# A change to a kernel

A Trainium2 kernel in Tile for eight cores. Each change is traced through the code before it is run; then its result is given, and at the end why.

## The inputs

From the reference program:

~~~python
D_MODEL = 1024
BATCH = 1
SEQ = 512
DEPTH = 1
N_MIXERS = 2
MEM_LEN = 256
D_FF = 2752
LN_EPS = 1e-5
ALPHA = (2 * DEPTH) ** 0.25
BETA_INIT = (8 * DEPTH) ** -0.25
GDN_HEADS = 6
GDN_DK = 128
GDN_DV = 128
GDN_W = GDN_HEADS * GDN_DV
GDN_CONV = 4
GDN_CHUNK = 64
DSA_HEADS = 12
DSA_DH = 64
DSA_W = DSA_HEADS * DSA_DH
DSA_KV_RANK = 256
IDX_HEADS = 8
IDX_DIM = 64
TOPK_MAX = 256
Q_BLOCK = 128
MEM_HEADS = 4
MEM_DH = 64
MEM_W = MEM_HEADS * MEM_DH
GDN_IN = 4 * GDN_W + 2 * GDN_HEADS + MEM_W
DSA_IN = DSA_W + DSA_KV_RANK + IDX_HEADS * IDX_DIM + IDX_DIM + IDX_HEADS + MEM_W
MIX_OUT = GDN_W + MEM_W
kernel_name = "hybrid_gdn_dsa_macaron_deepnorm"
~~~

The reference program's inputs, by name, type and shape, before any split over the cores:

~~~text
x: bfloat16 [1, 512, 1024]
mem: bfloat16 [1, 256, 1024]
l0_ffn1_w_in: bfloat16 [1024, 5504]
l0_ffn1_w_out: bfloat16 [2752, 1024]
l0_ln1_g: bfloat16 [1024]
l0_ln1_b: bfloat16 [1024]
l0_w_in: bfloat16 [1024, 3340]
l0_conv_w: bfloat16 [4, 2304]
l0_a_log: bfloat16 [6]
l0_dt_bias: bfloat16 [6]
l0_onorm_g: bfloat16 [128]
l0_w_mem_kv: bfloat16 [1024, 512]
l0_w_o: bfloat16 [1024, 1024]
l0_ln2_g: bfloat16 [1024]
l0_ln2_b: bfloat16 [1024]
l0_ffn2_w_in: bfloat16 [1024, 5504]
l0_ffn2_w_out: bfloat16 [2752, 1024]
l0_ln3_g: bfloat16 [1024]
l0_ln3_b: bfloat16 [1024]
l1_ffn1_w_in: bfloat16 [1024, 5504]
l1_ffn1_w_out: bfloat16 [2752, 1024]
l1_ln1_g: bfloat16 [1024]
l1_ln1_b: bfloat16 [1024]
l1_w_in: bfloat16 [1024, 1864]
l1_kv_norm_g: bfloat16 [256]
l1_w_uk: bfloat16 [12, 64, 256]
l1_w_uv: bfloat16 [12, 256, 64]
l1_kidx_ln_g: bfloat16 [64]
l1_kidx_ln_b: bfloat16 [64]
l1_w_mem_kv: bfloat16 [1024, 512]
l1_w_o: bfloat16 [1024, 1024]
l1_ln2_g: bfloat16 [1024]
l1_ln2_b: bfloat16 [1024]
l1_ffn2_w_in: bfloat16 [1024, 5504]
l1_ffn2_w_out: bfloat16 [2752, 1024]
l1_ln3_g: bfloat16 [1024]
l1_ln3_b: bfloat16 [1024]
~~~

## The kernel

This version passes the check below. Parts that the changes do not touch are left out, as marked.

~~~python
import numpy as np
import ml_dtypes
from concourse import mybir, bass
from concourse.libnrt import PhysicalAddress, get_dma_mask_from_physical, logical_to_physical_core_id
from concourse.kernels.custom_comms.operand import DstId, remote_transfer
ALPHA = 2.0 ** 0.25
G = [list(range(8))]
F32 = mybir.dt.float32
BF = mybir.dt.bfloat16
ACT = mybir.ActivationFunctionType
OP = mybir.AluOpType
AX = mybir.AxisListType
ET_ = mybir.EngineType
ALL = ("core_a", "core_b", "hbm")
FF = 344
KTS = [(0, 128), (128, 128), (256, 88)]
NLVL = 7
NENG = 8
KORD = [(b, h) for b in range(4) for h in range(2)]
def input_shard_spec():
    return {
        "l0_ffn1_w_out": (ALL, None),
        "l0_ffn2_w_out": (ALL, None),
    }
def _consts():
# ... lines 26 to 29 left out
    for lv in range(NLVL):
        b = 1 << lv
        j, i = p[:, None], p[None, :]
        lm.append(((j // (2 * b) == i // (2 * b)) & ((j // b) % 2 == 0) & ((i // b) % 2 == 1)).astype(np.float32))
    sel = np.zeros((128, 4, 64), np.float32)
    for c in range(4):
# ... lines 36 to 45 left out
    cf = np.concatenate([pm, pm4], axis=1).astype(np.float32)
    return cb, cf
def kernel(tc, ins, outs):
    nc = tc.nc
# ... lines 50 to 54 left out
    with tc.sbuf_pool(name="w", bufs=1) as wp, tc.sbuf_pool(name="s", bufs=1) as sp, \
            tc.psum_pool(name="pa", bufs=8) as pa, \
            tc.manual_schedule(engines={ET_.PE, ET_.Activation, ET_.DVE}):
        def A(shape=(128, 512), dt=F32, name="a"):
            return pa.tile(list(shape), dt, name=name, tag="a")
        def B(shape=(128, 512), dt=F32, name="b"):
            return pa.tile(list(shape), dt, name=name, tag="a")
        mm = nc.tensor.matmul
        nc.scalar.preload_act_table(ACT.Silu)
        wz = wp.tile([128, 512], BF, name="wz")
        nc.vector.memset(wz[:], 0.0)
        def warm(n):
            w = A(name="warm")
            for i in range(n):
                mm(w[:], lhsT=wz[:, 0:128], rhs=wz[:], start=True, stop=True)
        warm(7)
        cb = wp.tile([128, cb_np.shape[1]], BF, name="cb")
        nc.sync.dma_start(out=cb[:, 0:128], in_=cb_d[:, 0:128])
        x_d = ins["x"][0]
        xs = [sp.tile([128, 1024], BF, name=f"xs{c}", tag=f"xs{c}") for c in range(4)]
# ... lines 75 to 77 left out
        def load_wi(name, split):
            w = wp.tile([128, 8, 2 * FF], BF, name=name)
            src = ins[name].rearrange("(k p) f -> p k f", p=128)
            n = 8 // split
            for s in range(split):
                nc.sync.dma_start(out=w[:, s * n:(s + 1) * n, 0:FF], in_=src[:, s * n:(s + 1) * n, bass.ds(pid * FF, FF)])
                nc.sync.dma_start(out=w[:, s * n:(s + 1) * n, FF:2 * FF], in_=src[:, s * n:(s + 1) * n, bass.ds(pid * FF + 2752, FF)])
            return w
        def load_wo(name):
            w = wp.tile([128, 3, 1024], BF, name=name)
            nc.sync.dma_start(out=w[:, 0:2, :], in_=ins[name][0:256, :].rearrange("(k p) f -> p k f", p=128))
            nc.sync.dma_start(out=w[0:88, 2, :], in_=ins[name][256:344, :])
            return w
        wi1 = load_wi("l0_ffn1_w_in", 2)
        cw_s = sp.tile([12, 128], BF, name="cw_s")
# ... lines 93 to 96 left out
        cf = wp.tile([128, cf_np.shape[1]], F32, name="cf")
# ... lines 98 to 104 left out
        ro = so + 512
        nmask = cb[:, ro + 640:ro + 768]
        aI = [cb[:, ro + 128 + 256 * i:ro + 256 + 256 * i] for i in range(2)]
        aIw = [[cb[:, ro + 128 + 256 * i:ro + 384 + 256 * i], cb[:, ro + 256 * i:ro + 256 + 256 * i]] for i in range(2)]
        pmm, pm4 = [cf[:, 128 * i:128 * (i + 1)] for i in range(2)]
        onesb = wp.tile([128, 1], BF, name="onesb")
        nc.gpsimd.memset(onesb[:], 1.0)
        eps5 = wp.tile([128, 1], F32, name="eps5")
        nc.gpsimd.memset(eps5[:], 1e-5)
        phalf = wp.tile([128, 4], F32, name="phalf")
        nc.gpsimd.memset(phalf[:], 0.5)
        nmask0 = wp.tile([128, 128], BF, name="nmask0")
        nc.gpsimd.tensor_scalar(out=nmask0[:], in0=lmask[0], scalar1=30000.0, scalar2=-30000.0, op0=OP.mult, op1=OP.add)
        epsq = wp.tile([128, 1], F32, name="epsq")
        nc.gpsimd.memset(epsq[:], 1e-6 * 128e-5)
        xres = sp.tile([128, 512], BF, name="xres")
        for h in range(2):
            nc.sync.dma_start(out=xres[h * 64:(h + 1) * 64, :], in_=x_d[bass.ds(pid * 64, 64), h * 512:(h + 1) * 512])
        def load_ln(i, hold):
            g = wp.tile([128, 2, 256], BF, name=f"ln{i}")
            hold(g[:, :, 0:1])
            for j, nm in enumerate(("g", "b")):
                d = ins[f"l0_ln{i}_{nm}"]
                for q in range(4):
                    nc.sync.dma_start(out=g[q * 32:(q + 1) * 32, j, :], in_=d[q * 256:(q + 1) * 256].unsqueeze(0).to_broadcast([32, 256]))
            return g
        lnr_s = sp.tile([32, 128], BF, name="lnr_s")
        for i, nm in enumerate(("ln1_g", "ln1_b", "ln2_g", "ln2_b")):
            nc.sync.dma_start(out=lnr_s[i * 8:(i + 1) * 8, :], in_=ins["l0_" + nm].rearrange("(k p) -> k p", p=128))
        mem_s = sp.tile([128, 2, 1024], BF, name="mem_s")
        nc.sync.dma_start(out=mem_s[:], in_=ins["mem"][0].rearrange("(c p) d -> p c d", p=128))
        wkv = wp.tile([128, 8, 512], BF, name="wkv")
        nc.sync.dma_start(out=wkv[:], in_=ins["l0_w_mem_kv"].rearrange("(k p) f -> p k f", p=128))
        win = ins["l0_w_in"].rearrange("(k p) f -> p k f", p=128)
        wba = wp.tile([128, 8, 12], BF, name="wba")
        nc.sync.dma_start(out=wba[:], in_=win[:, :, 3072:3084])
        gp_b = sp.tile([128, 2, 6], BF, name="gp_b")
        nc.sync.dma_start(out=gp_b[:, 0, :], in_=ins["l0_a_log"][:].unsqueeze(0).to_broadcast([128, 6]))
        nc.sync.dma_start(out=gp_b[:, 1, :], in_=ins["l0_dt_bias"][:].unsqueeze(0).to_broadcast([128, 6]))
        wqm = wp.tile([128, 8, 256], BF, name="wqm")
        nc.sync.dma_start(out=wqm[:], in_=win[:, :, 3084:3340])
        wg = wp.tile([128, 4, 8, 128], BF, name="wg")
        def load_wg(m):
            nc.sync.dma_start(out=wg[:, m, :, :], in_=win[:, :, bass.ds(head * 128 + 768 * m, 128)])
        load_wg(1)
        ong_b = sp.tile([128, 1], BF, name="ong_b")
        nc.sync.dma_start(out=ong_b[:], in_=ins["l0_onorm_g"][:].unsqueeze(1))
        xT = sp.tile([128, 8, 512], BF, name="xT")
# ... lines 153 to 158 left out
        def pack_wi(wi, nm, k0, k1, cp):
            for o, c, n in ((0, 256, 64), (64, FF + 256, 64), (128, 320, 24), (160, FF + 320, 24)):
                cp(wrs[nm][:, k0:k1, o:o + n], wi[:, k0:k1, c:c + n])
        def wr_tile(nm):
            wrs[nm] = wp.tile([128, 8, 192], BF, name=f"wr{nm}", tag="wr")
            for o in (152, 184):
                nc.gpsimd.memset(wrs[nm][:, :, o:o + 8], 0.0)
# ... lines 166 to 169 left out
        def ffn_up(rhs, wi, nm):
            wr = wrs[nm]
            hT = sp.tile([128, 3, 512], BF, name=f"hT{nm}", tag="hT")
            ps = [[A(name="g"), A(name="u")] for _ in range(2)]
            pt, pa_mix = A((128, 256), name="gut"), A(name="gu")
            def full(m, j, i):
                k, r = rhs[i]
                mm(ps[m][j][:], lhsT=wi[:, k, j * FF + m * 128:j * FF + m * 128 + 128], rhs=r, start=(i == 0), stop=(i == 7))
            def mix(i):
                k, r = rhs[i]
                mm(pa_mix[:], lhsT=wr[:, k, 0:128], rhs=r, start=(i == 0), stop=(i == 7))
            def tail(i):
                k, r = rhs[i]
                n = r.shape[1] // 2
                for h in range(2):
                    mm(pt[h * 64:(h + 1) * 64, :], lhsT=wr[:, k, 128:192], rhs=r[:, h * n:(h + 1) * n], start=(i == 0), stop=(i == 7))
            def prod(o, g, u, sg):
                nc.scalar.activation(sg, g, ACT.Silu)
                nc.vector.tensor_tensor(out=o, in0=sg, in1=u, op=OP.mult)
# ... lines 189 to 195 left out
            sg = [sp.tile([128, 512], BF, name=f"sg{nm}{m}", tag=f"sg{m}") for m in range(3)]
# ... lines 197 to 203 left out
            sgt = sp.tile([128, 256], BF, name=f"sgt{nm}", tag="sgt")
# ... lines 205 to 209 left out
            for h in range(2):
                sl = slice(h * 256, (h + 1) * 256)
                prod(hT[0:64, 2, sl], pa_mix[0:64, sl], pa_mix[64:128, sl], sg[2][64:128, sl])
            return hT
        def down_pair(hT, wo, rhs, put, first, last):
            ys = [[A(name="y")] for _ in rhs]
# ... lines 216 to 231 left out
        def put2(dst, y, i):
            if len(y) == 2:
                nc.vector.tensor_copy(dst[:, 0:256], y[0][:])
                nc.scalar.copy(dst[:, 256:512], y[1][:])
            elif i == 0:
                nc.vector.tensor_copy(dst, y[0][:])
            else:
                nc.scalar.copy(dst, y[0][:])
        def scatter(cc, recv, send, i):
            return cc.remote_dma_broadcast_einops(recv.rearrange("p c f -> p (c f)"), send.rearrange("p c f -> p (c f)"),
                                                  remote_sem=cc.sems[i], rearrange="R (S t) f -> S (R t) f", sizes={"t": 16})
        sent = []
        def ffn_down(hT, wo, nm):
            ysend = [sp.tile([128, 4, 512], BF, name=f"ysend{nm}{j}", tag=f"ysend{j}") for j in range(2)]
            yrecv = [sp.tile([128, 4, 512], BF, name=f"yrecv{nm}{j}", tag=f"yrecv{j}") for j in range(2)]
            sent.extend(ysend)
            parts = [(0, 0, 4), (1, 0, 2), (1, 2, 4)]
            with tc.collective(replica_groups=G, shared_outs=[y[:] for y in yrecv], sems=3) as cc:
                incs = []
                def send():
                    j, a, b = parts[len(incs)]
                    incs.append(scatter(cc, yrecv[j][:, a:b], ysend[j][:, a:b], len(incs)))
                for j in range(2):
                    rr = lambda p, n, kt, j=j: wo[p:n, kt, :].rearrange("p (h j f) -> p h j f", h=2, j=2)[:, :, j, :]
# ... lines 256 to 259 left out
                for i, (j, a, b) in enumerate(parts):
                    cc.wait_inc(cc.sems[i], incs[i], acquire=[yrecv[j][:, a:b]])
            return yrecv
        def ffn_down_tok(hT, wo, nm):
            ysend = [sp.tile([128, 2, 1024], BF, name=f"ysend{nm}{p}", tag=f"ysend{p}") for p in range(2)]
            yrecv = [sp.tile([128, 2, 1024], BF, name=f"yrecv{nm}{p}", tag=f"yrecv{p}") for p in range(2)]
            parts = [(0, 0, 2), (1, 0, 1), (1, 1, 2)]
            with tc.collective(replica_groups=G, shared_outs=[y[:] for y in yrecv], sems=3) as cc:
                incs = []
                for t in range(4):
# ... lines 270 to 272 left out
                    if t > 0:
                        p, a, b = parts[len(incs)]
                        incs.append(scatter(cc, yrecv[p][:, a:b], ysend[p][:, a:b], len(incs)))
                for i, (p, a, b) in enumerate(parts):
                    cc.wait_inc(cc.sems[i], incs[i], acquire=[yrecv[p][:, a:b]])
            return yrecv
        def residual_tok(snd, p):
            z = A((128, 256), name=f"z{p}")
            for n, (i, b2) in enumerate([(i, b2) for i in range(2) for b2 in range(2)]):
                for q in range(4):
                    mm(z[q * 32:(q + 1) * 32, :], lhsT=snd[q % 2][:, b2, q // 2, p * 32:(p + 1) * 32], rhs=aIw[i][b2], start=(n == 0), stop=False)
            return z
        def sel_tok(z, yrecv, p):
            for c in range(2):
                for q in range(4):
                    mm(z[q * 32:(q + 1) * 32, :], lhsT=sel[c][:, 0:32], rhs=yrecv[p][:, c, q * 256:(q + 1) * 256], start=False, stop=(c == 1))
        def tok_stats(z, nm):
            return tok_rest(tok_bn(z, nm), nm)
        def tok_bn(z, nm):
            st = sp.tile([128, 6], F32, name=f"st{nm}")
            nc.vector.bn_stats(st[:], z[:])
            return st
        def tok_rest(st, nm):
            return tok_fin(tok_aggr(st, nm), nm)
        def tok_aggr(st, nm):
            mv = sp.tile([128, 2], F32, name=f"mv{nm}")
            nc.vector.bn_aggr(mv[:], st[:])
            return mv
        def tok_fin(mv, nm):
            nc.vector.scalar_tensor_tensor(out=mv[:, 1:2], in0=mv[:, 0:1], scalar=mv[:, 0:1], in1=mv[:, 1:2], op0=OP.mult, op1=OP.add)
            pst = B((128, 2), F32, "pst")
            mm(pst[:], lhsT=pm4, rhs=mv[:], start=True, stop=True)
            s = sp.tile([128, 4], F32, name=f"s{nm}")
            nc.vector.tensor_scalar(out=s[:, 1:2], in0=pst[:, 0:1], scalar1=pst[:, 0:1], scalar2=pst[:, 1:2], op0=OP.mult, op1=OP.subtract)
            nc.vector.tensor_copy(s[:, 0:1], pst[:, 0:1])
            nc.scalar.activation(s[:, 2:3], s[:, 1:2], ACT.Ln, scale=-1.0, bias=eps5[:])
            nc.scalar.activation(s[:, 3:4], s[:, 2:3], ACT.Exp, scale=-0.5)
            return s
        def residual_x():
            z = [A((128, 256), name=f"z{j}") for j in range(2)]
            for j in range(2):
                for i in range(2):
                    for h in range(2):
                        mm(z[j][h * 64:(h + 1) * 64, :], lhsT=aI[i][:, h * 64:(h + 1) * 64], rhs=xres[:, j * 256:(j + 1) * 256], start=(i == 0), stop=False)
            return z
        def residual_T(snd):
            z = [A((128, 256), name=f"z{j}") for j in range(2)]
            for j in range(2):
                for n, (i, b2) in enumerate([(i, b2) for i in range(2) for b2 in range(2)]):
                    for h in range(2):
                        mm(z[j][h * 64:(h + 1) * 64, :], lhsT=snd[j][:, b2, h, :], rhs=aIw[i][b2], start=(n == 0), stop=False)
            return z
        def sel_reduce(z, yrecv, j):
            for c in range(4):
                for h in range(2):
                    mm(z[j][h * 64:(h + 1) * 64, :], lhsT=sel[c], rhs=yrecv[j][:, c, h * 256:(h + 1) * 256], start=False, stop=(c == 3))
        def ln_stats(z, nm, between, after=None, pre=None):
            st = sp.tile([128, 2, 6], F32, name=f"st{nm}")
# ... lines 331 to 333 left out
            mv = sp.tile([128, 2], F32, name=f"mv{nm}")
# ... lines 335 to 341 left out
            s = sp.tile([128, 6], F32, name=f"s{nm}")
            nc.vector.tensor_tensor(out=s[:, 1:2], in0=mv[:, 0:1], in1=pst[:, 0:1], op=OP.subtract)
            nc.vector.scalar_tensor_tensor(out=s[:, 2:3], in0=s[:, 1:2], scalar=s[:, 1:2], in1=pst[:, 1:2], op0=OP.mult, op1=OP.add)
            nc.scalar.activation(s[:, 3:4], s[:, 2:3], ACT.Ln, bias=eps5[:])
            nc.scalar.activation(s[:, 4:5], s[:, 3:4], ACT.Exp, scale=-0.5)
            zc = sp.tile([128, 256], F32, name=f"zc{nm}", tag="zc")
            nc.vector.tensor_scalar(out=zc[:], in0=z[0][:], scalar1=pst[:, 0:1], scalar2=None, op0=OP.subtract)
            nc.vector.tensor_scalar(out=s[:, 0:1], in0=pst[:, 0:1], scalar1=-1.0, scalar2=None, op0=OP.mult)
            nc.scalar.mul(s[:, 5:6], s[:, 0:1], s[:, 4:5])
            return s, zc
        def ln_gather(z, szc, gT, nm, mid=None):
            s, zc = szc
            zn = sp.tile([128, 512], BF, name=f"zn{nm}", tag="zn")
            for b in range(2):
                sl = slice(b * 128, b * 128 + 128)
                nc.vector.tensor_scalar(out=zn[:, sl], in0=zc[:, sl], scalar1=s[:, 4:5], scalar2=None, op0=OP.mult)
            nc.scalar.activation(zn[:, 256:512], z[1][:], ACT.Identity, bias=s[:, 5:6], scale=s[:, 4:5])
            snd = [sp.tile([128, 2, 2, 64], BF, name=f"snd{nm}{i}") for i in range(2)]
            rcv = [sp.tile([128, 8, n], BF, name=f"rcv{nm}{i}", tag=f"rcv{i}") for i, n in enumerate((64, 64, 128, 128, 128))]
# ... lines 361 to 366 left out
            for b in range(4):
                k = b
                nc.vector.tensor_scalar(out=snd[b // 2][:, b % 2, 0, :], in0=tp[b][0][:, 0, :], scalar1=gT[:, 0, k:k + 1], scalar2=gT[:, 1, k:k + 1], op0=OP.mult, op1=OP.add)
                k = 4 + b
                nc.scalar.activation(snd[b // 2][:, b % 2, 1, :], tp[b][1][:, 0, :], ACT.Identity, bias=gT[:, 1, k:k + 1], scale=gT[:, 0, k:k + 1])
            return snd, rcv
        def gather(cc, rcv, snd):
            return [bcast(cc, i, rcv[i][:], snd[0][:, 0, i, :] if i < 2 else snd[(i - 1) // 2][:, (i - 1) % 2].rearrange("p h t -> p (h t)")) for i in range(5)]
        def piece(rcv, b, h):
            return rcv[b + 1][:, :, h * 64:(h + 1) * 64] if b else rcv[h][:, :, :]
        def bcast(cc, i, rcv, snd):
            return cc.remote_dma_broadcast_einops(rcv, snd, remote_sem=cc.sems[i], repeat="R p f -> S p R f")
        warm(1)
        hT1 = ffn_up([(k, xT[:, k, :]) for k in range(8)], wi1, 1)
        cwp = B((128, 12), BF, "cwp")
        nc.tensor.transpose(out=cwp[:], in_=cw_s[:], identity=idb[0:12, 0:12])
        cw = sp.tile([128, 12], F32, name="cw")
        nc.vector.tensor_copy(cw[:], cwp[:])
        diag = wp.tile([128, 12, 128], BF, name="diag")
        for i in range(12):
            nc.gpsimd.tensor_scalar(out=diag[:, i, :], in0=idb, scalar1=cw[:, i:i + 1], scalar2=None, op0=OP.mult)
        P1 = [{l: sp.tile([128, 2, 128], BF, name=f"P{g}_{l}") for l in range(1, NLVL)} for g in range(2)]
# ... lines 389 to 391 left out
        qz = sp.tile([128, 2, 128], BF, name="qz")
        nc.gpsimd.memset(qz[:], 0.0)
        raw = [sp.tile([128, 515], BF, name=f"raw{m}") for m in range(3)]
# ... lines 395 to 402 left out
        lnT = sp.tile([128, 4, 8], F32, name="lnT")
        nc.vector.tensor_copy(lnT[:], lnp[:].rearrange("p (a k) -> p a k", a=4))
        negA = sp.tile([128, 6], F32, name="negA")
        dtb = sp.tile([128, 6], F32, name="dtb")
        nc.vector.tensor_copy(dtb[:], gp_b[:, 1, :])
        z1 = residual_x()
        memT = sp.tile([128, 8, 256], BF, name="memT")
        def mem_t(k2):
            t = B((128, 2, 2, 128), BF, "mtp")
            for kk in range(2):
                for c in range(2):
                    nc.tensor.transpose(out=t[:, kk, c, :], in_=mem_s[:, c, (k2 * 2 + kk) * 128:(k2 * 2 + kk + 1) * 128], identity=idb)
            nc.scalar.copy(memT[:, k2 * 2:k2 * 2 + 2, :], t[:].rearrange("p a c t -> p a (c t)"))
        mem_t(0)
        mem_t(1)
# ... lines 418 to 420 left out
        def sel_z1(j):
            if j:
                sel_reduce(z1, yr1, 1)
                mem_t(3)
                nc.scalar.activation(negA[:], gp_b[:, 0, :], ACT.Exp)
        KT = sp.tile([128, 2, 256], BF, name="KT")
        Vm = sp.tile([128, 2, 256], BF, name="Vm")
        pk = A((128, 2, 256), F32, "pk")
        pkv = {}
        def mem_k(m, ks):
            for k in ks:
                mm(pk[:, m, :], lhsT=wkv[:, k, m * 128:(m + 1) * 128], rhs=memT[:, k, :], start=(k == 0), stop=(k == 7))
        def mem_v(mt, ks):
            if ks[0] == 0:
                pkv[mt] = A((128, 256), F32, "pv")
            for k in ks:
                mm(pkv[mt][:], lhsT=memT[:, k, mt * 128:(mt + 1) * 128], rhs=wkv[:, k, 256:512], start=(k == 0), stop=(k == 7))
            if ks[-1] == 7 and mt:
                acopy(Vm[:, mt, :], pkv[mt][:])
        LO, HI = range(4), range(4, 8)
        def after1():
            mem_k(0, HI)
            mem_k(1, LO)
# ... lines 444 to 448 left out
        grc = sp.tile([128, 8, 12], F32, name="grc")
        gsn = sp.tile([128, 2, 6], F32, name="gsn")
        with tc.collective(replica_groups=G, shared_outs=[r[:] for r in rcv1] + [grc[:]], sems=6) as cc:
# ... lines 452 to 455 left out
                    mm(pba[d * 64:(d + 1) * 64, :, :].rearrange("p a s -> p (a s)"), lhsT=snd1[b // 2][:, b % 2, h, :], rhs=wba[:, h * 4 + b, :], start=(i == 0), stop=(i == 7))
            gt = sp.tile([128, 5, 6], F32, name="gt")
            eb, zz, nz, ez, lz = [gt[:, i, :] for i in range(5)]
            nc.scalar.activation(eb, pba[:, 0, :], ACT.Exp, scale=-1.0)
            nc.vector.tensor_tensor(out=zz, in0=pba[:, 1, :], in1=dtb[:], op=OP.add)
            nc.vector.scalar_tensor_tensor(out=nz, in0=zz, scalar=-1.0, in1=zz, op0=OP.mult, op1=OP.min)
            pq = B((128, 2, 64), F32, "pq")
            for m in range(2):
                for i, (b, h) in enumerate(KORD):
                    mm(pq[:, m, :], lhsT=wqm[:, h * 4 + b, m * 128:(m + 1) * 128], rhs=snd1[b // 2][:, b % 2, h, :], start=(i == 0), stop=(i == 7))
            for hh in range(2):
                nc.vector.tensor_copy(qz[hh * 64:(hh + 1) * 64, :, hh * 64:(hh + 1) * 64], pq[hh * 64:(hh + 1) * 64, :, :])
            nc.scalar.activation(ez, nz, ACT.Exp)
            nc.scalar.activation(lz, ez, ACT.Ln, bias=1.0)
            nc.scalar.preload_act_table(ACT.Tanh)
            nc.vector.tensor_scalar(out=gsn[:, 0, :], in0=eb, scalar1=-1.0, scalar2=-1.0, op0=OP.mult, op1=OP.add)
            nc.vector.scalar_tensor_tensor(out=lz, in0=zz, scalar=0.0, in1=lz, op0=OP.max, op1=OP.add)
            nc.vector.scalar_tensor_tensor(out=gsn[:, 1, :], in0=lz, scalar=-1.0, in1=negA[:], op0=OP.mult, op1=OP.mult)
            incs.append(bcast(cc, 5, grc[:], gsn[:].rearrange("p a s -> p (a s)")))
            for i, r in enumerate(rcv1 + [grc]):
                cc.wait_inc(cc.sems[i], incs[i], acquire=[r[:]])
        pk2 = [A((128, 256), name="projk") for _ in range(2)]
        def stepk(ix):
            for i, g in ix:
                b, h = KORD[i]
                mm(pk2[g][:], lhsT=wg[:, 1, h * 4 + b, :], rhs=piece(rcv1, b, h)[:, g * 4:(g + 1) * 4, :], start=(i == 0), stop=(i == 7))
        both = lambda *ks: [(i, g) for i in ks for g in range(2)]
        stepk(both(0, 1))
        mem_v(0, range(4, 6))
        psc = A((128, 2, 256), F32, "psc")
        for m in range(2):
            mm(psc[:, m, :], lhsT=qz[:, m, :], rhs=KT[:, m, :], start=True, stop=True)
        stepk(both(2, 3, 4, 5))
        mem_v(0, range(6, 8))
        stepk([(6, 0), (7, 0), (6, 1), (7, 1)])
        nmx = sp.tile([128, 2], F32, name="nmx")
        nc.vector.tensor_reduce(out=nmx[:], in_=psc[:], axis=AX.X, op=OP.max, negate=True)
        pe_ = sp.tile([128, 2, 256], BF, name="pe_")
        sm = sp.tile([128, 4], F32, name="sm")
        for m in range(2):
            nc.scalar.activation(pe_[:, m, :], psc[:, m, :], ACT.Exp, bias=nmx[:, m:m + 1], accum_out=sm[:, m:m + 1])
        def proj_start(m):
            p = A(name="proj")
            def step(a, n):
                for i in range(a, a + n):
                    b, h = KORD[i]
                    mm(p[:], lhsT=wg[:, m, h * 4 + b, :], rhs=piece(rcv1, b, h), start=(i == 0), stop=(i == 7))
            return p, step
        sil = [sp.tile([128, 512], BF, name=f"sil{m}") for m in range(3)]
        th = [sp.tile([128, 512], F32, name=f"th{m}", tag=f"xs{m}") for m in range(4)]
        qT, kT, vT = sil
        H = lambda t, g: t[:, g * 256:(g + 1) * 256]
        C = lambda t, c: t[:, c * 128:(c + 1) * 128]
        def conv_mm(m, pc, a, n, js=range(4)):
            for j in js:
                mm(pc[:, a:a + n], lhsT=diag[:, j * 3 + m, :], rhs=raw[m][:, j + a:j + a + n], start=(j == 0), stop=(j == 3))
        def silu2(m, pc, a, n):
            nc.scalar.activation(th[m][:, a:a + n], pc[:, a:a + n], ACT.Tanh, scale=0.5)
            nc.vector.scalar_tensor_tensor(out=sil[m][:, a:a + n], in0=th[m][:, a:a + n], scalar=1.0, in1=pc[:, a:a + n], op0=OP.add, op1=OP.mult)
        gsel = sp.tile([128, 2, 4], F32, name="gsel")
        gv = grc[:].rearrange("p (c two) (w s) -> p two w c s", two=2, w=2)
        for hf in range(2):
            nc.vector.tensor_copy(gsel[hf * 64:(hf + 1) * 64].unsqueeze(3), gv[hf * 64:(hf + 1) * 64, hf, :, :, bass.ds(head, 1)])
        nrb, graw = gsel[:, 0, :], gsel[:, 1, :]
        nc.scalar.copy(raw[1][:, 3:259], pk2[0][:])
        nc.scalar.copy(Vm[:, 0, :], pkv[0][:])
        ghl = sp.tile([128, 2, 4], BF, name="ghl")
        nc.vector.tensor_copy(ghl[:, 0, :], graw)
        nc.vector.tensor_copy(raw[1][:, 259:515], pk2[1][:])
        nc.vector.tensor_tensor(out=ghl[:, 1, :], in0=graw, in1=ghl[:, 0, :], op=OP.subtract)
        nc.vector.reciprocal(sm[:, 2:4], sm[:, 0:2])
        for m in range(2):
            nc.gpsimd.tensor_scalar(out=pe_[:, m, :], in0=pe_[:, m, :], scalar1=sm[:, 2 + m:3 + m], scalar2=None, op0=OP.mult)
        gx = sp.tile([128, 3, 4], F32, name="gx")
        ngx = sp.tile([128, 4], F32, name="ngx")
        pRs = []
        def gate_rows(masked, nc_=4):
            p = A((128, nc_, 128), F32, "pR")
            for c in range(nc_):
                for i in range(2):
                    mm(p[:, c, :], lhsT=ghl[:, i, c:c + 1].to_broadcast([128, 128]), rhs=mask01, start=(i == 0), stop=(i == 1 and masked is None))
                if masked is not None:
                    mm(p[:, c, :], lhsT=idb, rhs=masked, start=False, stop=True)
            pRs.append(p)
            return p
        wo_t = wp.tile([128, 8, 1024], BF, name="wo_t")
        wi2 = wp.tile([128, 8, 2 * FF], BF, name="wi2")
        wo2 = wp.tile([128, 3, 1024], BF, name="wo2")
        def hold(ap):
            if len(ap.shape) == 3:
                nc.gpsimd.tensor_copy(ap, rcv1[4][:, 0, 0:2].unsqueeze(2))
            else:
                nc.gpsimd.tensor_copy(ap, rcv1[4][0:1, 0, 0:1])
        hold(wg[0:1, 3, 0, 0:1])
        load_wg(3)
        hold(wo_t[0:1, 0, 0:1])
        nc.sync.dma_start(out=wo_t[:], in_=ins["l0_w_o"].rearrange("(k p) f -> p k f", p=128))
        hold(wi2[0:1, 0, 0:1])
        hold(wi2[0:1, 0, FF:FF + 1])
        src = ins["l0_ffn2_w_in"].rearrange("(k p) f -> p k f", p=128)
        nc.sync.dma_start(out=wi2[:, :, 0:FF], in_=src[:, :, bass.ds(pid * FF, FF)])
        nc.sync.dma_start(out=wi2[:, :, FF:2 * FF], in_=src[:, :, bass.ds(pid * FF + 2752, FF)])
        hold(wo2[0:1, 0, 0:1])
        hold(wo2[0:1, 2, 0:1])
        nc.sync.dma_start(out=wo2[:, 0:2, :], in_=ins["l0_ffn2_w_out"][0:256, :].rearrange("(k p) f -> p k f", p=128))
        nc.sync.dma_start(out=wo2[0:88, 2, :], in_=ins["l0_ffn2_w_out"][256:344, :])
        ln3 = load_ln(3, hold)
        sq = sp.tile([128, 512], BF, name="sq")
        cols = sp.tile([128, 5, 4], F32, name="cols")
        ss, sb, w_c, wn, v_c = [cols[:, i, :] for i in range(5)]
        eg = sp.tile([128, 3, 4], F32, name="eg")
        ET = sp.tile([128, 4, 128], F32, name="ET")
        ETm = sp.tile([128, 2, 128], F32, name="ETm")
        NT = sp.tile([128, 4, 128], BF, name="NT")
        NTm = [sp.tile([128, 4, 128], BF, name=f"NTm{l}") for l in range(NLVL)]
        mb2 = lambda l: lmask[l].unsqueeze(1).to_broadcast([128, 2, 128])
        idb2 = idb.unsqueeze(1).to_broadcast([128, 2, 128])
        Z = [sp.tile([128, 2, 128], BF, name=f"Z{g}") for g in range(2)]
        X = [sp.tile([128, 2, 128], BF, name=f"X{g}") for g in range(2)]
        pA_ = [None, None]
        pss = [None, None]
        pcK = [None, None]
        pq_, stepq = proj_start(0)
        pv_, stepv = proj_start(2)
        def vcopy(o, i):
            nc.vector.tensor_copy(o, i)
        def acopy(o, i):
            nc.scalar.copy(o, i)
        def x0(g):
            p = A((128, 2, 128), F32, "pX0")
            for i in range(2):
                mm(p[:, i, :], lhsT=Z[g][:, i, :], rhs=idb, start=True, stop=True)
            (acopy if g == 0 else vcopy)(X[g][:], p[:])
        def conv_k(g):
            pcK[g] = A((128, 256), name=f"pcK{g}")
            for j in range(4):
                mm(pcK[g][:], lhsT=diag[:, j * 3 + 1, :], rhs=raw[1][:, j + g * 256:j + g * 256 + 256], start=(j == 0), stop=(j == 3))
        def silk(g):
            nc.scalar.activation(H(th[1], g), pcK[g][:], ACT.Tanh, scale=0.5)
            nc.vector.scalar_tensor_tensor(out=H(kT, g), in0=H(th[1], g), scalar=1.0, in1=pcK[g][:], op0=OP.add, op1=OP.mult)
        def sqk(g):
            nc.scalar.activation(H(sq, g), H(kT, g), ACT.Square)
        def kk(g):
            pA_[g] = A((128, 2, 128), F32, "pA_")
            for i in range(2):
                mm(pA_[g][:, i, :], lhsT=C(kT, 2 * g + i), rhs=C(kT, 2 * g + i), start=True, stop=True)
        def k2(g):
            pss[g] = B((128, 2), F32, "pss")
            for i in range(2):
                mm(pss[g][:, i:i + 1], lhsT=C(sq, 2 * g + i), rhs=onesb[:], start=True, stop=True)
        def et(g):
            for c in (2 * g, 2 * g + 1):
                nc.scalar.activation(ET[:, c, :], pRs[1][:, c, :], ACT.Exp, bias=ngx[:, c:c + 1])
        def wcols(g):
            cs = slice(2 * g, 2 * g + 2)
            nc.vector.scalar_tensor_tensor(out=sb[:, cs], in0=pss[g][:], scalar=4e-6, in1=nrb[:, cs], op0=OP.add, op1=OP.mult)
            nc.vector.reciprocal(wn[:, cs], sb[:, cs])
        def sscols(g):
            cs = slice(2 * g, 2 * g + 2)
            nc.vector.tensor_scalar(out=ss[:, cs], in0=pss[g][:], scalar1=4e-6, scalar2=None, op0=OP.add)
        def nt_a(g):
            cs = slice(2 * g, 2 * g + 2)
            for i in range(2):
                c = 2 * g + i
                nc.vector.scalar_tensor_tensor(out=NT[:, c, :], in0=pA_[g][:, i, :], scalar=wn[:, c:c + 1], in1=ET[:, c, :], op0=OP.mult, op1=OP.mult)
        def nt_b(g):
            cs = slice(2 * g, 2 * g + 2)
            for l in (0, 1):
                if l == 1:
                    nc.vector.tensor_tensor(out=Z[g][:], in0=NTm[0][:, cs], in1=idb2, op=OP.add)
                nc.vector.tensor_tensor(out=NTm[l][:, cs], in0=NT[:, cs], in1=mb2(l), op=OP.mult)
        stepq(0, 1)
        conv_k(0)
        conv_k(1)
        pg = B((128, 4), F32, "pg")
        for i in range(2):
            mm(pg[:], lhsT=mask01, rhs=ghl[:, i, :], start=(i == 0), stop=(i == 1))
        pRm = gate_rows(nmask0[:], 2)
        gate_rows(nmask)
        silk(0)
        nc.vector.tensor_scalar(out=ngx[:], in0=pg[:], scalar1=-1.0, scalar2=None, op0=OP.mult)
        silk(1)
        sqk(0)
        for c in range(2):
            nc.scalar.activation(ETm[:, c, :], pRm[:, c, :], ACT.Exp, bias=ngx[:, c:c + 1])
        et(0)
        sqk(1)
        et(1)
        kk(0)
        k2(0)
        stepq(1, 1)
        stepq(2, 1)
        wcols(0)
        kk(1)
        stepq(3, 1)
        k2(1)
        gate_rows(None)
        for c in range(2):
            nc.vector.scalar_tensor_tensor(out=NTm[0][:, c, :], in0=pA_[0][:, c, :], scalar=wn[:, c:c + 1], in1=ETm[:, c, :], op0=OP.mult, op1=OP.mult)
        nc.vector.tensor_tensor(out=Z[0][:], in0=NTm[0][:, 0:2], in1=idb2, op=OP.add)
        nt_a(0)
        nc.vector.tensor_tensor(out=NTm[1][:, 0:2], in0=NT[:, 0:2], in1=mb2(1), op=OP.mult)
        sscols(0)
        stepq(4, 2)
        nc.vector.tensor_copy(gx[:, 0, :], pg[:])
        nc.vector.tensor_copy(gx[:, 2, :], pRs[1][:, :, 127])
        nc.vector.tensor_tensor(out=gx[:, 1, :], in0=gx[:, 2, :], in1=gx[:, 0, :], op=OP.subtract)
        eR = sp.tile([128, 4, 128], F32, name="eR")
        x0(0)
        wcols(1)
        nt_a(1)
        sscols(1)
        nc.gpsimd.tensor_scalar(out=w_c, in0=wn, scalar1=-1.0, scalar2=None, op0=OP.mult)
        nc.gpsimd.tensor_tensor(out=v_c, in0=ss, in1=phalf[:], op=OP.pow)
        qdT = sp.tile([128, 512], BF, name="qdT")
        sqq = sp.tile([128, 512], BF, name="sqq")
        QKT = sp.tile([128, 4, 128], BF, name="QKT")
        RHS = sp.tile([128, 4, 256], BF, name="RHS")
        Kd = sp.tile([128, 4, 128], BF, name="Kd")
        Gt = sp.tile([128, 512], F32, name="Gt")
        ong = sp.tile([128, 1], F32, name="ong")
        nc.gpsimd.tensor_copy(ong[:], ong_b[:])
        kt_s = sp.tile([128, 4, 128], BF, name="kt_s")
        omT = sp.tile([128, 2, 64], BF, name="omT")
        pT = sp.tile([128, 2, 2, 128], BF, name="pT")
        T = {}
        MM = 0.263
        def work():
            stepq(6, 1); yield MM
            stepq(7, 1); yield MM
            for i in range(8):
                stepv(i, 1); yield MM
                if i < 2:
                    nc.scalar.copy(raw[0][:, 3 + i * 256:259 + i * 256], H(pq_, i))
            for g in range(2):
                nc.scalar.copy(raw[2][:, 3 + g * 256:259 + g * 256], H(pv_, g))
            ktp = B((128, 4, 128), BF, "ktp")
            for c in range(4):
                nc.tensor.transpose(out=ktp[:, c, :], in_=C(kT, c), identity=idb)
            nc.vector.tensor_copy(kt_s[:], ktp[:])
            bc = lambda i: eg[:, i, :].unsqueeze(2).to_broadcast([128, 4, 128])
            nc.gpsimd.tensor_tensor(out=RHS[:, :, 128:256], in0=kt_s[:], in1=bc(0), op=OP.mult)
            nc.gpsimd.tensor_tensor(out=Kd[:], in0=kt_s[:], in1=bc(1), op=OP.mult)
            yield MM
            pc = [A((128, 256), name=f"pcQ{g}") for g in range(2)]
            for g in range(2):
                for j in range(4):
                    mm(pc[g][:], lhsT=diag[:, j * 3, :], rhs=raw[0][:, j + g * 256:j + g * 256 + 256], start=(j == 0), stop=(j == 3))
                    if j == 1:
                        yield MM
                nc.scalar.activation(H(qT, g), pc[g][:], ACT.Silu)
                yield MM
            nc.scalar.activation(sqq[:], qT[:], ACT.Square, scale=1.31072 ** 0.5)
            nc.gpsimd.tensor_tensor(out=qdT[:], in0=qT[:], in1=eR[:].rearrange("p c t -> p (c t)"), op=OP.mult)
            pc = [A((128, 256), name=f"pcV{g}") for g in range(2)]
            for g in range(2):
                for j in range(4):
                    mm(pc[g][:], lhsT=diag[:, j * 3 + 2, :], rhs=raw[2][:, j + g * 256:j + g * 256 + 256], start=(j == 0), stop=(j == 3))
                    if j == 1:
                        yield MM
                nc.scalar.activation(H(vT, g), pc[g][:], ACT.Silu)
                yield MM
            pQ = A((128, 4, 128), F32, "pQ")
            for c in range(4):
                mm(pQ[:, c, :], lhsT=C(kT, c), rhs=C(qT, c), start=True, stop=True)
            nc.vector.tensor_tensor(out=QKT[:], in0=pQ[:], in1=ET[:], op=OP.mult)
            yield MM
            vtp = [B((128, 2, 128), BF, f"vtp{g}") for g in range(2)]
            for c in range(4):
                nc.tensor.transpose(out=vtp[c // 2][:, c % 2, :], in_=C(vT, c), identity=idb)
            for c in range(4):
                if c < 2:
                    nc.scalar.mul(RHS[:, c, 0:128], vtp[c // 2][:, c % 2, :], v_c[:, c:c + 1])
                else:
                    nc.vector.tensor_scalar(out=RHS[:, c, 0:128], in0=vtp[c // 2][:, c % 2, :], scalar1=v_c[:, c:c + 1], scalar2=None, op0=OP.mult)
            yield MM
        def work2():
            pgt, sg_ = proj_start(3)
            for i in range(7):
                sg_(i, 1); yield MM
            sg_(7, 1)
            nc.scalar.activation(Gt[:], pgt[:], ACT.Silu)
            yield MM
        wk = [work(), work2()]
        credit = [0.0]
        def fill(t=0.3):
            credit[0] += t
            while credit[0] > 0 and wk:
                d = next(wk[0], None)
                if d is None:
                    wk.pop(0)
                else:
                    credit[0] -= d
        def drain(n):
            while len(wk) > n:
                for _ in wk[0]:
                    pass
                wk.pop(0)
            credit[0] = 0.0
        def cols_of(t, l, odd):
            return t.rearrange("p i (n two b) -> p i n two b", two=2, b=1 << l)[:, :, :, odd, :]
        def cview(t, l):
            return t.rearrange("p i (n b) -> p i n b", b=1 << l)
        def p_step(g, l, cp=None):
            p = cview(A((128, 2, 64), F32, "pP")[:], l)
            xe = cols_of(X[g][:], l, 0)
            for i in range(2):
                mm(p[:, i], lhsT=NTm[l][:, 2 * g + i, :], rhs=xe[:, i], start=True, stop=True)
            (cp or (acopy if g == 0 else vcopy))(cols_of(P1[g][l][:], l, 0), p)
        def y_step(g, l, cp=None):
            pe1 = cols_of(P1[g][l][:], l, 0)
            if l < NLVL - 1:
                xe = cols_of(X[g][:], l, 0)
                p = cview(A((128, 2, 64), F32, "pX")[:], l)
                for i in range(2):
                    mm(p[:, i], lhsT=idb, rhs=xe[:, i], start=True, stop=False)
                    mm(p[:, i], lhsT=Z[g][:, i, :], rhs=pe1[:, i], start=False, stop=True)
                (cp or acopy)(xe, p)
            zo = cols_of(Z[g][:], l, 1)
            p = cview(A((128, 2, 64), F32, "pZ")[:], l)
            for i in range(2):
                mm(p[:, i], lhsT=P1[g][l][:, i, :], rhs=zo[:, i], start=True, stop=True)
            nc.vector.tensor_tensor(out=zo, in0=p, in1=zo, op=OP.add)
        UW = sp.tile([128, 4, 256], BF, name="UW")
        U = lambda c: UW[:, c, 0:128]
        W = lambda c: UW[:, c, 128:256]
        MT = sp.tile([128, 2, 128], BF, name="MT")
        PT = sp.tile([128, 4, 128], BF, name="PT")
        S = [None] + [sp.tile([128, 128], BF, name=f"S{c}") for c in (1, 2, 3)]
        pU = [None] * 4
        def u_mm(c):
            pU[c] = A((128, 256), F32, "pU")
            mm(pU[c][:], lhsT=Z[c // 2][:, c % 2, :], rhs=RHS[:, c, :], start=True, stop=True)
        def u_ev(c):
            if c % 2 == 0:
                nc.vector.tensor_scalar(out=UW[:, c, :], in0=pU[c][:], scalar1=w_c[:, c:c + 1], scalar2=None, op0=OP.mult)
            else:
                nc.scalar.mul(UW[:, c, :], pU[c][:], w_c[:, c:c + 1])
        def s_mm(c):
            p = A((128, 128), F32, "pS")
            mm(p[:], lhsT=Kd[:, c, :], rhs=U(c), start=True, stop=(c == 0))
            if c > 0:
                mm(p[:], lhsT=MT[:, c - 1, :], rhs=S[c][:], start=False, stop=True)
            (vcopy if c == 2 else acopy)(S[c + 1][:], p[:])
        def m_mm(c):
            p = A((128, 128), F32, "pM")
            mm(p[:], lhsT=W(c), rhs=Kd[:, c, :], start=True, stop=True)
            nc.vector.scalar_tensor_tensor(out=MT[:, c - 1, :], in0=idb, scalar=eg[:, 2, c:c + 1], in1=p[:], op0=OP.mult, op1=OP.subtract)
        def p_mm(c):
            p = A((128, 128), F32, "pPT")
            mm(p[:], lhsT=W(c), rhs=QKT[:, c, :], start=True, stop=True)
            nc.vector.tensor_tensor(out=PT[:, c, :], in0=C(qdT, c), in1=p[:], op=OP.subtract)
        osq = sp.tile([128, 512], BF, name="osq")
        ob_ = sp.tile([128, 512], F32, name="ob_", tag="xs0")
        rs2 = sp.tile([128, 512], F32, name="rs2", tag="xs1")
        osend = sp.tile([128, 512], BF, name="osend")
        def o_mm(p, i, c):
            mm(p[:, i, :], lhsT=U(c), rhs=QKT[:, c, :], start=True, stop=(c == 0))
            if c > 0:
                mm(p[:, i, :], lhsT=S[c][:], rhs=PT[:, c, :], start=False, stop=True)
        def rms_a(p, sl):
            p = p[:].rearrange("p c t -> p (c t)")
            nc.scalar.activation(osq[:, sl], p, ACT.Square)
        def rms_g(p, sl):
            p = p[:].rearrange("p c t -> p (c t)")
            nc.vector.scalar_tensor_tensor(out=ob_[:, sl], in0=p, scalar=ong[:], in1=Gt[:, sl], op0=OP.mult, op1=OP.mult)
        pms = {}
        def rms_q(sl):
            pms[sl.start] = A((128, sl.stop - sl.start), F32, "pms")
            mm(pms[sl.start][:], lhsT=o1024, rhs=sqq[:, sl], start=True, stop=False)
        def rms_ln(sl):
            mm(pms[sl.start][:], lhsT=o128, rhs=osq[:, sl], start=False, stop=True)
            nc.scalar.activation(rs2[:, sl], pms[sl.start][:], ACT.Ln, bias=epsq[:])
        def rms_exp(sl):
            nc.scalar.activation(rs2[:, sl], rs2[:, sl], ACT.Exp, scale=-0.5)
            nc.vector.tensor_tensor(out=osend[:, sl], in0=ob_[:, sl], in1=rs2[:, sl], op=OP.mult)
        fill()
        p_step(0, 1)
        nc.scalar.activation(eg[:], gx[:], ACT.Exp)
        fill()
        y_step(0, 1)
        nt_b(1)
        for l in range(2, NLVL):
            for g in range(2):
                cs = slice(2 * g, 2 * g + 2)
                nc.gpsimd.tensor_tensor(out=NTm[l][:, cs], in0=NT[:, cs], in1=mb2(l), op=OP.mult)
        fill()
        p_step(0, 2)
        fill()
        x0(1)
        y_step(0, 2)
        nc.scalar.activation(eR[:], pRs[2][:], ACT.Exp)
        nc.scalar.preload_act_table(ACT.Silu)
        fill()
        for l in range(1, 5):
            cp = vcopy if l == 1 else None
            p_step(1, l, cp)
            fill()
            p_step(0, l + 2, cp)
            fill()
            y_step(1, l, cp)
            fill()
            y_step(0, l + 2, cp)
            fill()
        drain(1)
        u_mm(0); u_mm(1)
        u_ev(0); u_ev(1)
        p_step(1, 5)
        fill(0.3)
        s_mm(0)
        m_mm(1)
        y_step(1, 5)
        fill(0.3)
        p_mm(1)
        pOa = A((128, 2, 128), F32, "pOa")
        pOb = A((128, 1, 128), F32, "pOb")
        pOc = A((128, 1, 128), F32, "pOc")
        o_mm(pOa, 0, 0)
        p_step(1, 6, vcopy)
        s_mm(1)
        fill(0.3)
        o_mm(pOa, 1, 1)
        y_step(1, 6)
        lo, hi = slice(0, 256), slice(256, 512)
        rms_a(pOa, lo)
        drain(0)
        u_mm(2); u_mm(3)
        u_ev(2); u_ev(3)
        nc.scalar.preload_act_table_set("natural_log_exp_and_others")
        ppt = B((128, 2, 2, 128), BF, "ppt")
        for m in range(2):
            for mt in range(2):
                nc.tensor.transpose(out=ppt[:, m, mt, :], in_=pe_[:, m, mt * 128:(mt + 1) * 128], identity=idb)
        rms_q(lo)
        m_mm(2)
        p_mm(2)
        p_mm(3)
        s_mm(2)
        o_mm(pOb, 0, 2)
        nc.vector.tensor_copy(pT[:], ppt[:])
        rms_a(pOb, slice(256, 384))
        rms_ln(lo)
        mem_v(1, range(0, 3))
        o_mm(pOc, 0, 3)
        rms_a(pOc, slice(384, 512))
        rms_g(pOa, lo)
        rms_exp(lo)
        rms_q(hi)
        mem_v(1, range(3, 6))
        rms_ln(hi)
        rms_g(pOb, slice(256, 384))
        rms_g(pOc, slice(384, 512))
        rms_exp(hi)
        mem_v(1, range(6, 8))
        z2 = residual_T(snd1)
        po = B((128, 2, 128), F32, "po")
        for m in range(2):
            for mt in range(2):
                mm(po[:, m, :], lhsT=Vm[:, mt, m * 128:(m + 1) * 128], rhs=pT[:, m, mt, :], start=(mt == 0), stop=(mt == 1))
        for hh in range(2):
            nc.vector.tensor_copy(omT[hh * 64:(hh + 1) * 64, :, :], po[hh * 64:(hh + 1) * 64, :, hh * 64:(hh + 1) * 64])
        warm(1)
        wr_tile(2)
        pack_wi(wi2, 2, 0, 8, nc.scalar.copy)
        orecv = sp.tile([128, 8, 64], BF, name="orecv")
        with tc.collective(replica_groups=G, shared_outs=[orecv[:]], sems=1) as cc:
            inc = cc.remote_dma_broadcast_einops(orecv[:], osend[:], remote_sem=cc.sems[0], rearrange="R p (S t) -> S p R t")
            cc.wait_inc(cc.sems[0], inc, acquire=[orecv[:]])
        def w_o(j, kts):
            for kt in kts:
                l = omT[:, kt - 6, :] if kt >= 6 else orecv[:, kt, :]
                for h in range(2):
                    mm(z2[j][h * 64:(h + 1) * 64, :], lhsT=l, rhs=wo_t[:, kt, h * 512 + j * 256:h * 512 + (j + 1) * 256], start=False, stop=(kt == 5))
# ... lines 929 to 939 left out
        for b, h in KORD:
            rhs2.append((h * 4 + b, piece(rcv2, b, h).rearrange("p r (c t) -> p c r t", c=4)))
        fin = [sp.tile([128, 8, 256], BF, name=f"fin{j}") for j in range(2)]
        for j in range(2):
            nc.gpsimd.memset(fin[j][:], 0.0)
        lnv = sp.tile([128, 2, 256], BF, name="lnv")
# ... lines 946 to 949 left out
        x3b = [sp.tile([128, 256], BF, name=f"x3b{p}") for p in range(2)]
        z3 = [residual_tok(snd2, 0)]
        sel_tok(z3[0], yr2, 0)
        z3.append(residual_tok(snd2, 1))
        s3 = [tok_stats(z3[0], "30")]
        tf = [sp.tile([128, 256], F32, name=f"tf{p}") for p in range(2)]
        def centre(p):
            nc.vector.scalar_tensor_tensor(out=tf[p][:], in0=z3[p][:], scalar=s3[p][:, 0:1], in1=lnv[:, 0, :], op0=OP.subtract, op1=OP.mult)
        def scale(p):
            nc.vector.scalar_tensor_tensor(out=x3b[p][:], in0=tf[p][:], scalar=s3[p][:, 3:4], in1=lnv[:, 1, :], op0=OP.mult, op1=OP.add)
# ... lines 960 to 963 left out
        scale(0)
        s3.append(tok_fin(mv, "31"))
        centre(1)
        scale(1)
# ... lines 968 to 988 left out
~~~

## The check

Each version is built for the chip and then run in the instruction-level simulator with its race detector on. The run must end, and the outputs must be finite and agree with the reference within bounds. A version can fail by a data race, a semaphore race, a deadlock, NaN or inf, wrong values, a read of memory that it has not written, or a refusal by the build. The simulator fills memory that was never written with NaN and refuses most reads of bytes that still belong to an earlier tile. Tile gives a tile its slot at its first write; tiles of one tag take their slots in the order in which the code first writes them, while other ready work may be reordered; a deadlock over slots is found when the kernel is built.

## Change 1, to the kernel above

~~~diff
--- before.py
+++ after.py
@@ -529,15 +529,15 @@
         gx = sp.tile([128, 3, 4], F32, name="gx")
         ngx = sp.tile([128, 4], F32, name="ngx")
         pRs = []
-        def gate_rows(masked, nc_=4):
-            p = A((128, nc_, 128), F32, "pR")
-            for c in range(nc_):
+        def gate_rows(masked, p=None, cs=range(4)):
+            if p is None:
+                p = A((128, 4, 128), F32, "pR")
+                pRs.append(p)
+            for c in cs:
                 for i in range(2):
                     mm(p[:, c, :], lhsT=ghl[:, i, c:c + 1].to_broadcast([128, 128]), rhs=mask01, start=(i == 0), stop=(i == 1 and masked is None))
                 if masked is not None:
                     mm(p[:, c, :], lhsT=idb, rhs=masked, start=False, stop=True)
-            pRs.append(p)
-            return p
         wo_t = wp.tile([128, 8, 1024], BF, name="wo_t")
         wi2 = wp.tile([128, 8, 2 * FF], BF, name="wi2")
         wo2 = wp.tile([128, 3, 1024], BF, name="wo2")
@@ -596,7 +596,8 @@
         def sqk(g):
             nc.scalar.activation(H(sq, g), H(kT, g), ACT.Square)
         def kk(g):
-            pA_[g] = A((128, 2, 128), F32, "pA_")
+            if g:
+                pA_[g] = A((128, 2, 128), F32, "pA_")
             for i in range(2):
                 mm(pA_[g][:, i, :], lhsT=C(kT, 2 * g + i), rhs=C(kT, 2 * g + i), start=True, stop=True)
         def k2(g):
@@ -605,7 +606,7 @@
                 mm(pss[g][:, i:i + 1], lhsT=C(sq, 2 * g + i), rhs=onesb[:], start=True, stop=True)
         def et(g):
             for c in (2 * g, 2 * g + 1):
-                nc.scalar.activation(ET[:, c, :], pRs[1][:, c, :], ACT.Exp, bias=ngx[:, c:c + 1])
+                nc.scalar.activation(ET[:, c, :], pRs[0][:, c, :], ACT.Exp, bias=ngx[:, c:c + 1])
         def wcols(g):
             cs = slice(2 * g, 2 * g + 2)
             nc.vector.scalar_tensor_tensor(out=sb[:, cs], in0=pss[g][:], scalar=4e-6, in1=nrb[:, cs], op0=OP.add, op1=OP.mult)
@@ -630,8 +631,11 @@
         pg = B((128, 4), F32, "pg")
         for i in range(2):
             mm(pg[:], lhsT=mask01, rhs=ghl[:, i, :], start=(i == 0), stop=(i == 1))
-        pRm = gate_rows(nmask0[:], 2)
-        gate_rows(nmask)
+        pAR = A((128, 4, 128), F32, "pAR")
+        pRm = pAR[:, 0:2, :]
+        pA_[0] = pAR[:, 2:4, :]
+        gate_rows(nmask0[:], pRm, range(2))
+        gate_rows(nmask, None, range(2))
         silk(0)
         nc.vector.tensor_scalar(out=ngx[:], in0=pg[:], scalar1=-1.0, scalar2=None, op0=OP.mult)
         silk(1)
@@ -643,6 +647,7 @@
         et(1)
         kk(0)
         k2(0)
+        gate_rows(nmask, pRs[0], range(2, 4))
         stepq(1, 1)
         stepq(2, 1)
         wcols(0)
@@ -658,7 +663,7 @@
         sscols(0)
         stepq(4, 2)
         nc.vector.tensor_copy(gx[:, 0, :], pg[:])
-        nc.vector.tensor_copy(gx[:, 2, :], pRs[1][:, :, 127])
+        nc.vector.tensor_copy(gx[:, 2, :], pRs[0][:, :, 127])
         nc.vector.tensor_tensor(out=gx[:, 1, :], in0=gx[:, 2, :], in1=gx[:, 0, :], op=OP.subtract)
         eR = sp.tile([128, 4, 128], F32, name="eR")
         x0(0)
@@ -844,7 +849,7 @@
         fill()
         x0(1)
         y_step(0, 2)
-        nc.scalar.activation(eR[:], pRs[2][:], ACT.Exp)
+        nc.scalar.activation(eR[:], pRs[1][:], ACT.Exp)
         nc.scalar.preload_act_table(ACT.Silu)
         fill()
         for l in range(1, 5):
~~~

### Trace

1. The hunks, in order.
- `gate_rows` now takes an optional tile `p` and an iterable `cs`. It makes and appends a `[128, 4, 128]` F32 tile of tag "a" only when `p is None`, and it returns nothing.
- `kk(g)` allocates `pA_[g]` only for g = 1.
- `et(g)` reads `pRs[0]` instead of `pRs[1]`.
- The set-up makes one tile `pAR`, with `pRm = pAR[:, 0:2, :]` and `pA_[0] = pAR[:, 2:4, :]`. It calls `gate_rows(nmask0[:], pRm, range(2))` and then `gate_rows(nmask, None, range(2))`.
- After `kk(0)` and `k2(0)` comes `gate_rows(nmask, pRs[0], range(2, 4))`.
- `gx[:, 2, :]` reads `pRs[0][:, :, 127]`.
- `eR` reads `pRs[1]`.

2. Indices into `pRs`. Before, the appends were pRm (0), the nmask tile (1) and the unmasked tile (2). Now the pRm call passes `p`, so it appends nothing. The call `gate_rows(nmask, None, range(2))` appends index 0, the later call on `pRs[0]` appends nothing, and `gate_rows(None)` appends index 1 with `cs=range(4)`. The readers `et` and `gx` use 0 and `eR` uses 1. Every index names the intended tile.

3. Shapes and banks. `pAR` is 4 × 128 × 4 = 2048 bytes per partition, exactly one bank. `pRm` holds columns 0 to 255 and `pA_[0]` columns 256 to 511. In `gate_rows` on `pRm`, c = 0 and 1 give `p[:, c, :]` of `[128, 128]`, matching the 128 columns of `mask01`. In `kk(0)`, i = 0 and 1 give `pA_[0][:, i, :]`, columns 256 to 383 and 384 to 511. There is no overlap with `pRm`.

4. Does sharing that bank disturb an accumulation? For c = 0 three matmuls run: `start=True`, then `start=False`, then the `idb` one with `stop=True`; c = 1 is the same. The groups follow one another. `kk(0)` then issues `start=True, stop=True` on other columns. The Trainium skill's PSUM page states that `first_mm` clears the written bits of the whole bank and not the data. No group of `pRm` is open by then, so the finished sums stay. This suspicion closes on values.

5. Is there a bank conflict in `pAR`? ScalarE reads `pRm[:, c, :]` for `ETm`, then PE writes `pA_[0]` in `kk(0)`. They touch disjoint columns of one bank. Tile orders any same-bank pair of two engines within one tensor, and these are one tile, so `kk(0)` waits for the `ETm` reads. Closed; the cost is time only.

6. Who writes `pRs[0]` and when? By hand, in the code's order:
- `gate_rows(nmask, None, range(2))` writes c = 0 and c = 1, columns 0 to 255. Nothing writes columns 256 to 511 here.
- `silk(0)`, `ngx`, `silk(1)`, `sqk(0)` and the two `ETm` activations follow.
- `et(0)` loops over c = 0 and 1 and reads `pRs[0][:, 0, :]` and `pRs[0][:, 1, :]`. Both are written.
- `sqk(1)` follows.
- `et(1)` loops over c = 2 and 3 and issues `nc.scalar.activation(ET[:, c, :], pRs[0][:, c, :], ACT.Exp, bias=ngx[:, c:c + 1])` on columns 256 to 383 and then 384 to 511.
- `kk(0)` and `k2(0)` follow.
- Only then does `gate_rows(nmask, pRs[0], range(2, 4))` write c = 2 and c = 3.

7. Could the dependency tracking turn this around, so that `et(1)` waits for the later matmuls? Dependencies are taken from the access history as instructions are traced. At `et(1)` the history of `pRs[0]` holds matmul writes of columns 0 to 255 only, so there is no write of columns 256 to 511 for it to follow. The later matmuls become writes after a read: they wait for `et(1)`, not the reverse. The context also has `tc.manual_schedule(engines={ET_.PE, ET_.Activation, ET_.DVE})`, and even free reordering would have to honour that write-after-read edge. So the read comes first on every schedule.

8. Does some earlier line write those bytes of the tile? The tile is fresh from `A((128, 4, 128), F32, "pR")`, and its first write is c = 0. No memset touches it. A `start=True` matmul clears bits for the bank but writes no data outside its output, so columns 256 to 511 are not this tile's data. The tag has eight slots and the kernel has already cycled many tiles through them, so the slot would hold an earlier tile's bytes there. The simulator refuses such a read. The suspicion stands.

9. What would follow if the values were let through? `ET[:, 2:4]` feeds `nt_a(1)` and `QKT`, and nothing rewrites ET later. The late matmuls then serve only `gx[:, 2, :]`, which is read after them and is complete. Wrong values would be a later sign of the same fault.

10. Slots, in case the build stops first. Just before `x0(0)` the live tiles of tag "a" are `pq_`, `pg`, `pAR`, `pRs[0]`, `pss[0]`, `pA_[1]`, `pss[1]` and `pRs[1]`: eight. `pcK` left with `silk`. `pv_` is first written in `work()`, so it holds no slot yet. The next first write, `pX0`, needs one released. `nt_a(0)` on DVE ends `pAR` and `sscols(0)` ends `pss[0]`, both ahead of `x0(0)` and needing only earlier work. No cycle is seen in these lines. In the old version `pRm` had left by that point and `pA_[0]` held its own slot, so the count is unchanged.

11. Operand rules. The new slices are F32 PSUM outputs of PE. In `nt_a(0)` and the `NTm[0]` line, the one PSUM input of the DVE instruction is `pA_[0][:, i, :]`; `ET`, `ETm` and `wn` are in SBUF. That is within the one-PSUM-input limit. Nothing here gives the build cause to refuse.

12. Weighing. The shared bank, the indices, the slots and the operand rules all close. One fault remains and it is certain on every schedule: `et(1)` reads chunks 2 and 3 of `pRs[0]` before the only matmuls that write them, which the change placed after `k2(0)`. The forecast is that the run is stopped at this read of bytes that the tile has not written. NaN or wrong values would only be met after it.

Verdict before the run: it reads memory that it has not written, or goes out of bounds (chance of passing: 3 in 100).

### Result

The version read memory that it had not written, or went out of bounds.

~~~text
concourse.bass_interp.WorkerFailure: Worker process crashed during simulation: 1 (exit code 1), 2 (exit code 1), 3 (exit code 1), 4 (exit code 1), 5 (exit code 1), 6 (exit code 1), 7 (exit code 1), 8 (exit code 1)
Worker 1 raised RuntimeError: Attempt to read data for psum tensor pR_746 (id: 52) accessed memory that's potentially conflicting with
- y_390 (line 59, id: 21)
(The other workers' errors are in this exception's `raised`, and on stderr.)
~~~

## Trying a fix

Step 6 found it: et(1) reads chunks 2 and 3 of pRs[0], the message's pR_746 (id 52), before their matmuls. Step 8 explains y_390 (id 21, created at line 59 in A): its old bytes remain. Moving et(1) behind them keeps PE's deferred order.

~~~diff
--- before.py
+++ after.py
@@ -645,8 +645,8 @@
         et(0)
         sqk(1)
-        et(1)
         kk(0)
         k2(0)
         gate_rows(nmask, pRs[0], range(2, 4))
+        et(1)
         stepq(1, 1)
         stepq(2, 1)
~~~

Each chunk of pRs[0] is now written before et reads it. The late matmuls wait for et(0), and et(1) waits for them; neither waits for later work, so no cycle appears. ET[:, 2:4] is still ready before nt_a(1). No tile is added, and the eight slots before x0(0) still have a release in nt_a(0) or sscols(0). The remaining risk is a second fault hidden in the shared pAR tile, but its groups are closed and its columns are disjoint. Chance of passing: 93 in 100.

The patched version passed the check.

The run confirms that `et(1)` after the late `gate_rows` is accepted and the outputs agree; the patched version was not run on a chip. The patch cures the fault and keeps the change whole. It gives up the chance for `et(1)` to run before `kk(0)` and `k2(0)`. The forecast's "the eight slots before `x0(0)`" takes over the trace's count: in code order four are still live there.

## Why change 1 failed

The deciding rule is the check's own, that most reads of bytes still owned by an earlier tile are refused; this ScalarE read is one of them. A tile takes its slot at its first write, here the late-split tile's c = 0, and the writes ahead of `et(1)` covered only half of it, and Tile orders a read only after writes already traced.

In the kernel before the change, `gate_rows(nmask)` wrote all four chunks before any `et`.

A chip would be harmed: a `start=True` matmul clears the written bits of the bank and not its data, and no printed line writes those columns of the tile before the read, so `ET[:, 2:4]` would be the exponential of stale sums, and `nt_a(1)` and `QKT` use it (not run).

The trace in hindsight. The forecast was right, and for the right cause. Step 6 decided it by listing the order of calls; steps 7 and 8 closed the escapes, and the message confirms the earlier tile's data of step 8.

Step 10 is false in "Just before `x0(0)` the live tiles of tag "a" are" eight. Eight is the count after `gate_rows(None)`. In code order `nt_a(0)`, `sscols(0)` and the `gx` copies precede `x0(0)` and end `pAR`, `pss[0]`, `pg` and `pRs[0]`, which leaves four: `pq_`, `pA_[1]`, `pss[1]`, `pRs[1]`. Its finding of no cycle is not hurt.

The patched version's pass settles in the simulator that the shared bank and the `pRs` indices are accepted, and in the build that the slots are. No deciding step rested on left-out lines. The definition of `mask01` (step 3) and some allocations and reads of earlier tag "a" tiles (step 10) are in left-out lines.

To carry over. When the writes of one tile are split and part of them is moved later, list every reader of each chunk in code order and check that its writing call still stands above it, because Tile orders a read only after writes already traced.
